# A change to a kernel

A Trainium2 kernel in raw Bass. Each change is traced through the code before it is run; then its result is given, and at the end why.

## The inputs

From the reference program:

~~~python
D_MODEL = 1024
BATCH = 1
SEQ = 256
DEPTH = 1
HEAD_DIM = 64
N_HEADS_MIX = D_MODEL // HEAD_DIM
N_FOX = N_HEADS_MIX // 2
N_MOBA = N_HEADS_MIX - N_FOX
FOX_W = N_FOX * HEAD_DIM
MOBA_W = N_MOBA * HEAD_DIM
IN_COLS = 3 * FOX_W + N_FOX + 3 * MOBA_W
FOX_Q_BLOCK = 128
MOBA_BLOCK = 256
MOBA_TOPK = 3
MOBA_Q_CHUNK = 16
N_BUCKETS = 32
MAX_DISTANCE = 128
N_MEM = 256
N_CROSS_HEADS = 4
CROSS_HEAD_DIM = D_MODEL // N_CROSS_HEADS
N_EXPERTS = 32
TOP_K = 4
D_EXPERT = D_MODEL
SWIGLU_LIMIT = 7.0
SWIGLU_ALPHA = 1.702
EXPERT_BLOCK = 128
DEEPNORM_ALPHA = (2 * DEPTH) ** 0.25
DEEPNORM_BETA = (8 * DEPTH) ** -0.25
LN_EPS = 1e-5
kernel_name = "fox_moba_hymba_deepnorm_moe"
_drawn_inputs = setup_inputs
def setup_inputs(seed: int = 0) -> dict:
    key = jax.random.key(seed)
    ks = jax.random.split(key, 24)
    D, L, F, E = D_MODEL, DEPTH, D_EXPERT, N_EXPERTS
    beta = DEEPNORM_BETA
    def nrm(k, shape, scale):
        return jax.random.normal(k, shape, jnp.float32) * scale
    col_scale = jnp.concatenate([
        jnp.ones((2 * FOX_W,), jnp.float32), jnp.full((FOX_W,), beta, jnp.float32),
        jnp.ones((N_FOX + 2 * MOBA_W,), jnp.float32), jnp.full((MOBA_W,), beta, jnp.float32)])
    return {
        "x": nrm(ks[0], (BATCH, SEQ, D), 1.0),
        "mem": nrm(ks[1], (BATCH, N_MEM, D), 1.0),
        "w_in": nrm(ks[2], (L, D, IN_COLS), D ** -0.5) * col_scale,
        "b_forget": 3.0 + nrm(ks[3], (L, N_FOX), 1.0),
        "w_mix_out": nrm(ks[4], (L, D, D), beta * D ** -0.5),
        "rel_bias": nrm(ks[5], (N_BUCKETS, N_MOBA), 0.5),
        "ln1_g": 1.0 + nrm(ks[6], (L, D), 0.02),
        "ln1_b": nrm(ks[7], (L, D), 0.02),
        "w_cq": nrm(ks[8], (L, D, D), D ** -0.5),
        "w_ck": nrm(ks[9], (L, D, D), D ** -0.5),
        "w_cv": nrm(ks[10], (L, D, D), beta * D ** -0.5),
        "w_co": nrm(ks[11], (L, D, D), beta * D ** -0.5),
        "ln2_g": 1.0 + nrm(ks[12], (L, D), 0.02),
        "ln2_b": nrm(ks[13], (L, D), 0.02),
        "w_router": nrm(ks[14], (L, D, E), D ** -0.5),
        "b_router": nrm(ks[15], (L, E), 0.01),
        "w_gate_up": nrm(ks[16], (L, E, D, 2 * F), beta * D ** -0.5),
        "b_gate_up": nrm(ks[17], (L, E, 2 * F), 0.01),
        "w_down": nrm(ks[18], (L, E, F, D), beta * F ** -0.5),
        "b_down": nrm(ks[19], (L, E, D), 0.01),
        "ln3_g": 1.0 + nrm(ks[20], (L, D), 0.02),
        "ln3_b": nrm(ks[21], (L, D), 0.02),
    }
def setup_inputs(seed=0):
    import zlib
    import numpy as np
    out = dict(_drawn_inputs(seed))
    spreads = {}
    factors = {'rel_bias': 2.713,
     'b_router': 20.811,
     'b_gate_up': 26.391,
     'b_down': 8.0,
     'ln3_g': 8.725,
     'ln3_b': 8.12}
    for name, (base, spread) in spreads.items():
        noise = np.random.default_rng([zlib.crc32(name.encode()), seed]).standard_normal(out[name].shape)
        drawn = base * np.exp(spread * noise) if base else spread * noise
        out[name] = __import__('jax').numpy.asarray(drawn.astype(out[name].dtype))
    for name, factor in factors.items():
        out[name] = (out[name] * factor).astype(out[name].dtype)
    return out
~~~

## The kernel

This version passes the check below. Parts that the changes do not touch are left out, as marked.

~~~python
import math
from contextlib import ExitStack
import numpy as np
import concourse.bass as bass
from concourse import mybir
P = 128
D = 1024
T = 256
TT = T // P
KD = D // P
HD = 64
NFOX = 8
# ... lines 13 to 43 left out
C_IO32 = C_IO64 + CAP
C_EID = C_IO32 + NE
C_BLK = C_EID + 1
C_EPS = C_BLK + 1
# ... lines 48 to 54 stand in the diff
CH = 6
GUC = 4
GUJ = KD // GUC
DNJ = KD // (CH - GUC)
# ... lines 59 to 69 stand in the diff
def t5_bucket(n):
    exact = NBUCKETS // 2
    if n < exact:
        return n
# ... lines 74 to 111 left out
def prefix_jobs():
    order = [("xT", j) for j in range(4)]
    order += [("qf", 0), ("qf", 1), ("fpart", 0), ("t5", 0), ("f", 0)]
    order += [("kf", 0), ("kf", 1)] + [("mT", j) for j in range(4)]
    order += [("vf", 0), ("vf", 1), ("cT", 0)]
    for what, *n in MIXER:
        if what == "p":
            order += [tuple(n)]
            continue
        s = n[0]
        if 0 <= s - 1 < NPAIR:
            order += [("pt", 2 * (s - 1)), ("pt", 2 * (s - 1) + 1)]
        if 0 <= s - 2 < NPAIR:
            order += [("o", s - 2)]
        if s < NPAIR:
            order += [("qk", 2 * s), ("qk", 2 * s + 1)]
    order += [("x1T", tt, h) for tt in range(TT) for h in range(2)]
    for what, *n in CROSS:
        if what == "p":
            order += [tuple(n)]
            continue
        s = n[0]
        order += ([("cqk", s)] if s < NCH else []) + ([("cpt", s - 1)] if 0 <= s - 1 < NCH else [])
        order += [("co", s - 2)] if 0 <= s - 2 < NCH else []
    order += [("gw", 0)]
    jobs = {name: (n % 8, n // 8) for n, name in enumerate(order)}
    count = [len([n for n in range(len(order)) if n % 8 == b]) for b in range(8)]
# ... lines 139 to 142 left out
def hybrid_layer(nc, x, mem, w_in, b_forget, w_mix_out, rel_bias, ln1_g, ln1_b, w_cq, w_ck, w_cv, w_co,
# ... lines 144 to 151 left out
    with ctx:
        ctx.enter_context(nc.allow_non_contiguous_dma("rows of weights, skewed and broadcast rows"))
        def sb(name, shape, dt=f32):
            return ctx.enter_context(nc.sbuf_tensor(name, shape, dt))
        def sem(name):
            return ctx.enter_context(nc.semaphore(name))
        ring = sb("ring", [P, CH, SLOT])
        K = sb("K", [P, NCONST])
        x_nat = sb("x_nat", [P, TT, D])
        reg_a = sb("reg_a", [P, 2048])
# ... lines 162 to 164 left out
        reg_k = sb("reg_k", [P, 2048])
# ... lines 166 to 170 left out
        PT = sb("PT", [P, 2, 512])
        NCt = sb("NCt", [P, 2, 3 * P])
        lncol = sb("lncol", [P, 6, KD])
# ... lines 174 to 209 left out
        lng = [reg_a[:, 0:1024], None, x_nat[:, 0, :]]
        lnb = [reg_a[:, 1024:2048], None, x_nat[:, 1, :]]
        t5row = L[0:NMOBA, 0, 0:3 * P]
        after = L[:, :, :].rearrange("p a b -> p (a b)")
        flat_a = reg_a[:, :]
        rep = K[:, C_MASK:C_MASK + 384].rearrange("p (j t q) -> p j t q", j=2, t=TT)
        repT = flat_a[0:NQ, 1536:2048].rearrange("p (j t) -> p j t", j=2)
        S = after[:, 1024:1280].rearrange("p (t c) -> p t c", t=TT)
        Sg = reg_k[:, 512:1024].rearrange("p (t c) -> p t c", t=TT)
        SgT = reg_k[:, 0:512].rearrange("p (i t) -> p i t", i=2)
# ... lines 220 to 224 left out
        t5t = reg_a[:, :].rearrange("p (h s) -> p h s", h=NMOBA)
        t5rev = t5t[:, :, ::-1]
        mem_nat = reg_a[:, :].rearrange("p (t d) -> p t d", t=2)
        y3 = reg_v
        diag = x_nat[:, :, :].rearrange("p s (k f) -> p s k f", k=KD)
        qT = reg_q[:, 0:2048].rearrange("p (i t) -> p i t", i=NPAIR)
        probsT = [PT[:, 0, 0:3 * P], PT[:, 1, 0:3 * P], NCt[:, 0, :], NCt[:, 1, :]]
        kT = reg_k[:, :].rearrange("p (i t) -> p i t", i=NH // 2)
        qcT = reg_q[:, 0:2048].rearrange("p (i t) -> p i t", i=KD)
        xgT = PT[:, :, :].rearrange("p a b -> p (a b)").rearrange("p (k c) -> p k c", k=KD)
# ... lines 235 to 239 left out
        ocT = reg_k[:, :].rearrange("p (k t) -> p k t", k=KD)
# ... lines 241 to 243 left out
        gbuf = reg_k[:, 1024:1536]
        ubuf = reg_k[:, 1536:2048]
        sig = flat_a[:, 0:512]
        x1 = reg_v
# ... lines 248 to 253 stand in the diff
        t5_dram = nc.dram_tensor("t5_rows", (NMOBA, 3 * P), f32).ap()
        c_dram = nc.dram_tensor("c_rows", (NFOX, T), f32).ap()
        filled = [sem(f"filled{b}") for b in range(8)]
        evacuated = [sem(f"evacuated{b}") for b in range(8)]
# ... lines 258 to 267 left out
        lncol2_in = sem("lncol2_in")
# ... lines 269 to 300 left out
        cand_ready = sem("cand_ready")
        pq_ready = sem("pq_ready")
        tab_done, tab_sb, pos_done, over_done = sem("tab_done"), sem("tab_sb"), sem("pos_done"), sem("over_done")
# ... lines 304 to 311 stand in the diff
        s_ready = sem("s_ready")
        sg_ready = sem("sg_ready")
        bsel_ready = sem("bsel_ready")
        xgTa_done, xgTb_done = sem("xgTa_done"), sem("xgTb_done")
        xgTa_sb, xgTb_sb = sem("xgTa_sb"), sem("xgTb_sb")
        gu_done, gu_read = sem("gu_done"), sem("gu_read")
# ... lines 318 to 342 left out
        def group_tile(g):
            s = GROUPS.index(g) % GSLOTS
            return ring[:, s, :].rearrange("p (k n) -> p k n", n=HALF)
        def wait_group(eng, g):
            n = GROUPS.index(g)
# ... lines 348 to 359 left out
        def chunk_source(e, c):
            if c < GUC:
                w = w_gate_up[0][bass.ds(e, 1), c * GUJ * P:(c + 1) * GUJ * P, :]
                return w.rearrange("o (p j) n -> p (o j) n", p=P)
            w = w_down[0][bass.ds(e, 1), (c - GUC) * DNJ * P:(c - GUC + 1) * DNJ * P, :]
            return w.rearrange("o (p j) n -> p (o j) n", p=P)
# ... lines 366 to 373 stand in the diff
        block = ctx.enter_context(nc.Block())
        @block.sync
        def _(sp):
            def load_small(g):
                if g == "qf":
                    sp.dma_start(K[:, 0:P], consts[:, 0:P]).then_inc(ident_in, 16)
                    sp.dma_start(x_nat[:, 0, :], x[0, 0:P, :]).then_inc(x_in[0], 16)
                    w = group_source(g)
                    for k0, k1, arrived in ((0, 2, first_in[0]), (2, 4, first_in[1]), (4, KD, group_in[0])):
                        sp.dma_start(group_tile(g)[:, k0:k1, :], w[:, k0:k1, :]).then_inc(arrived, 16)
# ... lines 384 to 386 left out
                elif g == "kf":
# ... lines 388 to 390 left out
                elif g == "vf":
                    sp.dma_start(mem_nat, mem[0].rearrange("(t p) d -> p t d", p=P)).then_inc(mem_in, 16)
                elif g == "vm":
                    for i, v in enumerate((ln1_g, ln1_b, ln2_g, ln2_b)):
                        sp.dma_start(lncol[:, i, :], v[0].rearrange("(k p) -> p k", p=P)).then_inc(lncol_in, 16)
                    sp.dma_start(wr[:, :, :], w_router[0].rearrange("(k p) n -> p k n", p=P)).then_inc(router_in, 16)
                    sp.dma_start(brow[:, :], b_router.to_broadcast([P, NE])).then_inc(router_in, 16)
                elif g == "wo0":
                    for i, v in enumerate((ln2_g, ln2_b)):
                        sp.dma_start(lncol[:, 4 + i, :].rearrange("p (c j) -> p c j", j=GUJ),
                                     v[0].rearrange("(c p j) -> p c j", p=P, j=GUJ)).then_inc(lncol2_in, 16)
            for n, g in enumerate(GROUPS):
# ... lines 403 to 408 left out
            def load_chunk(e, c, n):
                sp.dma_start(slot_tile(n, c), chunk_source(e, c)).then_inc(slot_in[n % NSLOT], 16)
            def load_half(n, j, arrived):
                e, c = OPENING[n]
                half = (GUJ if c < GUC else DNJ) // 2
                rows = slice(j * half, (j + 1) * half)
                sp.dma_start(slot_tile(n, c)[:, rows, :], chunk_source(e, c)[:, rows, :]).then_inc(arrived, 16)
            def wait_opening(n):
                e, c = OPENING[n]
                if e > 1:
                    wait_used(c, e + 1)
                elif c == GUC - 1:
                    sp.wait_ge(gu_done, e + 1)
                elif c == CH - 1:
                    sp.wait_ge(y_done, e + 1)
                else:
                    sp.wait_ge(chunks_used, e * (GUC - 1) + c + 1 if c < GUC else 2 * (GUC - 1) + e + 1)
            def wait_used(c, n):
                if c == GUC - 1:
                    sp.wait_ge(gu_done, n)
                elif c == CH - 1:
                    sp.wait_ge(y_done, n)
# ... lines 431 to 439 stand in the diff
                else:
                    wait_filled(sp, ("co" if slot == GSLOTS + 2 else "cqk", NCH - 1))
                if n == 0:
# ... lines 443 to 470 stand in the diff
                    wait_used(c, e)
                    load_chunk(e, c, c)
            for c in range(GUC):
                wait_used(c, NE - 2)
                load_chunk(NE - 2, c, FINAL[0, c])
            for c in range(GUC - 1):
                load_chunk(NE - 1, c, FINAL[1, c])
            wait_used(4, NE - 2)
            load_chunk(NE - 1, 3, FINAL[1, 3])
            wait_used(5, NE - 2)
            load_chunk(NE - 2, 4, FINAL[0, 4])
            wait_used(0, NE - 1)
            load_chunk(NE - 2, 5, FINAL[0, 5])
            for piece, (c, j0, j1) in zip(piece_in, PIECES):
                if j0 == 0:
                    wait_used(c - 3, NE - 1)
                sp.dma_start(slot_tile(FINAL[1, c], c)[:, j0:j1, :], chunk_source(NE - 1, c)[:, j0:j1, :]).then_inc(piece, 16)
# ... lines 488 to 491 left out
            with sp.If(pairs > 0):
                sp.wait_ge(y_done, NE)
                with sp.Fori(0, pairs * 2) as m:
                    e = sp.value_load(ctl[0:1, bass.ds(m, 1)], min_val=0, max_val=NE - 1)
                    for c in range(CH):
                        wait_used(c, m + NE)
                        load_chunk(e, c, c)
# ... lines 499 to 504 left out
        def _(pool):
# ... lines 506 to 509 left out
            def normalise(h, wid):
                pool.wait_ge(rsum_ready, h + 1)
                for tt, (a, b) in enumerate(wid):
                    last = nc.gpsimd.tensor_scalar(L[:, h % 4, a:b], L[:, h % 4, a:b],
                                                   rsums[:, h, tt:tt + 1], None, ALU.mult)
                last.then_inc(probs_ready, 1)
            def gain_and_bias(i, dst, tag):
                pool.wait_ge(ln_in[i], 32)
                for tt in range(TT):
                    wait_filled(pool, (tag, tt, 1))
                    nc.gpsimd.tensor_tensor(dst[:, tt, :], dst[:, tt, :], lng[i], ALU.mult).then_inc(gained, 1)
                    pool.wait_ge(gained, TT * i + tt + 1)
                    nc.gpsimd.tensor_tensor(dst[:, tt, :], dst[:, tt, :], lnb[i], ALU.add).then_inc(ln_out, 1)
# ... lines 523 to 525 left out
            nc.gpsimd.tensor_tensor(decay0, decay1[:, :, 0:P], diagonal, ALU.add)
            nc.gpsimd.tensor_tensor(decay1[:, :, P:T], decay1[:, :, P:T], diagonal, ALU.add).then_inc(decay_ready, 1)
# ... lines 528 to 532 left out
            for i in range(2):
                last = nc.gpsimd.tensor_tensor(gbw[:, i, :, :], wr[:, :, :],
                                               lncol[:, 2 + i, :].rearrange("p (k e) -> p k e", e=1).to_broadcast([P, KD, NE]),
                                               ALU.mult)
# ... lines 537 to 543 stand in the diff
                    lncol[:, 2 + i, :].rearrange("p (k f) -> p k f", f=1).to_broadcast([P, KD, P]), ALU.mult)
            last.then_inc(diag_ready, 1)
            pool.wait_ge(ln_in[2], 32)
            pool.wait_ge(xhat3_ready, 1)
            cols = slice(HALF, D)
            nc.gpsimd.tensor_tensor(y3[:, 0, cols], y3[:, 0, cols], lng[2][:, cols], ALU.mult).then_inc(gained3_pool, 1)
            pool.wait_ge(gained3_pool, 1)
            nc.gpsimd.tensor_tensor(y3[:, 0, cols], y3[:, 0, cols], lnb[2][:, cols], ALU.add).then_inc(biased_pool, 1)
            cols = slice(0, HALF)
            pool.wait_ge(gained3, 2)
            nc.gpsimd.tensor_tensor(y3[:, 1, cols], y3[:, 1, cols], lnb[2][:, cols], ALU.add).then_inc(biased_pool, 1)
        @block.scalar
        def _(act):
# ... lines 557 to 561 left out
            def copy(name, dst, src=None, scale=1.0):
                wait_filled(act, name)
                evac(nc.scalar.activation(dst, B(name)[:, :] if src is None else src, ACT.Copy, scale=scale), name)
            def two(name):
                return B(name)[:, :].rearrange("p (a t) -> p a t", a=2)
            act.dma_start(x_nat[:, 1, :], x[0, P:2 * P, :]).then_inc(x_in[1], 16)
# ... lines 568 to 575 left out
            chain(nc.scalar.activation(fz[:, 2, :], fz[:, 1, :], ACT.Exp, scale=-1.0))
            nc.scalar.activation(fz[:, 3, :], fz[:, 2, :], ACT.Ln, bias=1.0).then_inc(fl_ready, 1)
# ... lines 578 to 587 left out
            def evac_projection(g, j):
                if g == "qm":
                    copy((g, j), qT[:, 4 + 2 * j:6 + 2 * j, :], two((g, j)), HD ** -0.5)
                elif (g, j) == ("vm", 0):
                    copy((g, j), reg_v[:, 0, HALF:D])
                elif g[:2] == "cv":
                    c = int(g[2]) * HALF
                    copy((g, j), vc[:, j, c:c + HALF])
                elif g[:2] == "cq" and j == 0:
                    i = 4 * int(g[2])
                    copy((g, j), qcT[:, i:i + 2, :], B((g, j))[:, :].rearrange("p (a t) -> p a t", a=2), CHD ** -0.5)
            def exps(h, wid, src=None):
                act.wait_ge(logits_max, h + 1)
                for tt, (a, b) in enumerate(wid):
                    s = L[:, h % 4, a:b] if src is None else src[:, a:b]
                    last = nc.scalar.activation(L[:, h % 4, a:b], s, ACT.Exp, bias=negmax[:, h, tt:tt + 1],
# ... lines 604 to 625 left out
            def std(i, tt):
                act.wait_ge(var_ready, TT * i + tt + 1)
                nc.scalar.activation(rstd[:, i, tt, 0:1], mv[:, i, tt, 1:2], ACT.Sqrt,
                                     bias=K[:, C_EPS:C_EPS + 1]).then_inc(std_ready, 1)
            def xT_copy(tag, i, tt):
                name = (tag, tt, 0)
                wait_filled(act, name)
                for k in range(4):
                    last = nc.scalar.activation(reg_b[:, k, tt * P:(tt + 1) * P], B(name)[:, k * P:(k + 1) * P],
                                                ACT.Identity, scale=lncol[:, i, k:k + 1], bias=lncol[:, i + 1, k:k + 1])
# ... lines 636 to 642 left out
            nc.scalar.activation(x1[:, 1, HALF:D], x1[:, 1, HALF:D], ACT.Identity, scale=rstd[:, 0, 1, 1:2],
                                 bias=nmr[:, 1:2]).then_inc(xhat_act, 1)
# ... lines 645 to 665 left out
            def normalise(tt, half):
# ... lines 667 to 669 left out
                nc.scalar.activation(x2hat[:, tt, cols], x1[:, tt, cols], ACT.Identity, scale=rstd[:, 1, tt, 1:2],
                                     bias=nmr[:, tt:tt + 1]).then_inc(x2hat_ready, 1)
# ... lines 672 to 684 left out
            for tt in range(TT):
                last = nc.scalar.activation(E[:, tt, :], lg[:, tt, :], ACT.Exp, bias=ntop[:, tt:tt + 1])
# ... lines 687 to 690 left out
            def evac_xgT(half, m):
                act.wait_ge((xgTa_done, xgTb_done)[half], m)
                for j in range(4):
                    k = 4 * half + j
                    last = nc.scalar.activation(xgT[:, k, :], (xy_ps, tr_ps)[half][:, j * P:(j + 1) * P], ACT.Identity,
# ... lines 696 to 703 stand in the diff
                    nc.scalar.activation(sig, gbuf, ACT.Sigmoid, scale=SW_ALPHA).then_inc(sig_ready, 1)
                    if i == 0:
                        act.wait_ge(sgT_done, p + 1)
                        nc.scalar.activation(SgT[:, :, :], xy_ps[:, :].rearrange("p (i t) -> p i t", i=2),
                                             ACT.Copy).then_inc(sgT_sb, 1)
                    elif not last:
                        evac_xgT(1, p + 2)
                        evac_xgT(0, p + 2)
                    act.wait_ge(hT_done, p * 2 + (i + 1))
                    nc.scalar.activation(hT_last if last and i == 1 else hT, tr_ps[:, :], ACT.Copy).then_inc(hT_sb, 1)
            for i in range(2):
                act.wait_ge(g_ready, i + 1)
                nc.scalar.activation(sig, gbuf, ACT.Sigmoid, scale=SW_ALPHA).then_inc(sig_ready, 1)
                if i == 0:
                    act.wait_ge(sgT_done, 1)
                    nc.scalar.activation(SgT[:, :, :], xy_ps[:, :].rearrange("p (i t) -> p i t", i=2),
                                         ACT.Copy).then_inc(sgT_sb, 1)
                act.wait_ge(hT_done, i + 1)
                nc.scalar.activation(hT, tr_ps[:, :], ACT.Copy).then_inc(hT_sb, 1)
            evac_xgT(0, 2)
            evac_xgT(1, 2)
# ... lines 725 to 729 left out
            with act.If(extra > 0):
                evac_xgT(1, NE // 2 + 1)
                evac_xgT(0, NE // 2 + 1)
# ... lines 733 to 737 left out
            def normalise3(tt, half):
                std(2, tt)
                act.wait_ge(nmr3_ready, tt + 1)
                nc.scalar.activation(y3[:, 0, HALF:D] if tt == 0 else acc[tt][half][:, :], acc[tt][half][:, :], ACT.Identity,
                                     scale=rstd[:, 2, tt, 1:2], bias=nmr[:, tt:tt + 1]).then_inc(xhat3_ready, 1)
# ... lines 743 to 749 left out
        def _(dve):
# ... lines 751 to 755 left out
            def copy(name, dst, src=None):
                wait_filled(dve, name)
                evac(nc.vector.tensor_copy(dst, B(name)[:, :] if src is None else src), name)
# ... lines 759 to 767 left out
            evac(nc.vector.tensor_scalar(fz[:, 0, :], B(("f", 0))[0:NFOX, 0:T], bf[:, 0:1], None, ALU.add), ("f", 0))
            wait_evacuated(dve, ("f", 0))
            nc.vector.scalar_tensor_tensor(out=fz[:, 1, :], in0=fz[:, 0, :], scalar=-1.0, in1=fz[:, 0, :],
                                           op0=ALU.mult, op1=ALU.max).then_inc(fz_ready, 1)
# ... lines 772 to 776 left out
            nc.vector.tensor_tensor_scan(c8[0:NFOX, P:3 * P], K[0:NFOX, C_ONE:C_ONE + 1].to_broadcast([NFOX, T]),
                                         fz[:, 2, :], 0.0, ALU.mult, ALU.subtract).then_inc(c8_ready, 1)
# ... lines 779 to 785 left out
            evac(nc.vector.tensor_scalar(ccol[:, :, :], B(name)[:, 0:T].rearrange("p (a h) -> p a h", a=TT)[:, :, 0:NFOX],
                                         -1.0, None, ALU.mult), name)
            def evac_projection(g, j):
                if g == "km":
                    copy((g, j), kT[:, 4 + 2 * j:6 + 2 * j, :], two((g, j)))
                elif (g, j) == ("vm", 1):
                    copy((g, j), reg_v[:, 1, HALF:D])
                elif g[:2] == "ck":
                    i = 4 * int(g[2]) + 2 * j
                    copy((g, j), kcT[:, i:i + 2, :], two((g, j)))
                elif g[:2] == "cq" and j == 1:
                    i = 4 * int(g[2]) + 2
                    wait_filled(dve, (g, j))
                    evac(nc.vector.tensor_scalar(qcT[:, i:i + 2, :], two((g, j)), CHD ** -0.5, None, ALU.mult), (g, j))
# ... lines 800 to 850 left out
            def residual(i, src, dst, groups, tag):
                for tt in range(TT):
# ... lines 853 to 857 left out
                    if tt == 1:
                        nc.vector.tensor_scalar(nmr[:, tt:tt + 1], mv[:, i, tt, 0:1], rstd[:, i, tt, 1:2], -1.0,
                                                ALU.mult, ALU.mult).then_inc(nmr1_ready, 1)
                    for half in range(2 - tt):
                        cols = slice(half * HALF, (half + 1) * HALF)
                        nc.vector.tensor_scalar(dst[:, tt, cols], dst[:, tt, cols], mv[:, i, tt, 0:1], rstd[:, i, tt, 1:2],
                                                ALU.subtract, ALU.mult).then_inc(xhat_ready, 1)
# ... lines 865 to 876 left out
            for what, *item in CROSS:
# ... lines 878 to 881 left out
                if 1 <= h <= NCH:
# ... lines 883 to 885 left out
                    for tt in range(TT):
                        tile = L[:, (NH + h - 1) % 4, tt * NMEM:(tt + 1) * NMEM]
                        last = nc.vector.tensor_scalar(tile, tile, rsums[:, NH + h - 1, tt:tt + 1], None, ALU.mult)
# ... lines 889 to 895 left out
            nc.vector.tensor_reduce(out=gsum2[:, :, :], in_=gbw[:, :, :, :].rearrange("p s k e -> p s e k"), op=ALU.add,
# ... lines 897 to 901 left out
            evac(nc.vector.tensor_tensor(brow[:, :], B(name)[:, NE:2 * NE], brow[:, :], ALU.add), name)
            wait_evacuated(dve, name)
            def scaled(tt):
                inverse_std(1, tt)
                chain(nc.vector.tensor_scalar(nmr[:, tt:tt + 1], mv[:, 1, tt, 0:1], rstd[:, 1, tt, 1:2], -1.0,
                                              ALU.mult, ALU.mult))
                nc.vector.scalar_tensor_tensor(out=lgb[:, tt, :], in0=gcol[:, :], scalar=nmr[:, tt:tt + 1], in1=brow[:, :],
                                               op0=ALU.mult, op1=ALU.add).then_inc(nmr_ready, 1)
# ... lines 910 to 914 left out
            def logits(tt):
# ... lines 916 to 918 left out
                evac(nc.vector.scalar_tensor_tensor(out=lg[:, tt, :], in0=B(name)[:, 0:NE], scalar=rstd[:, 1, tt, 1:2],
                                                    in1=lgb[:, tt, :], op0=ALU.mult, op1=ALU.add), name)
                wait_evacuated(dve, name)
                chain(nc.vector.max(top[:, tt, :], lg[:, tt, :]))
            def mask(tt):
# ... lines 924 to 930 left out
                nc.vector.tensor_reduce(out=M[:, tt, :], in_=eq4[:, tt, :, :].rearrange("p j e -> p e j"), op=ALU.add,
                                        axis=AX).then_inc(mask_ready, 1)
            def ranks(tt):
# ... lines 934 to 936 left out
                evac(nc.vector.tensor_tensor(RK[:, tt, 0:NE], B(name)[:, 0:NE], M[:, tt, :], ALU.mult), name)
# ... lines 938 to 949 left out
            def places(dst, p, gates, tiles=range(TT)):
                for i in range(2):
                    for tt in tiles:
                        rk = RK[:, tt, bass.ds(p * 2 + i, 1)]
                        if gates:
                            last = nc.vector.tensor_scalar(
                                dst[:, tt, i * P:(i + 1) * P].rearrange("p (h c) -> p h c", h=2),
                                io64.rearrange("p (h c) -> p h c", h=1).to_broadcast([P, 2, CAP]), rk,
                                GT[:, tt, bass.ds(p * 2 + i, 1)], ALU.is_equal, ALU.mult)
# ... lines 959 to 961 left out
            def select(i, step):
                nc.vector.tensor_scalar(bsel[:, i, :], K[:, C_HM:C_HM + P], SEL[:, bass.ds(step, 1)], None,
                                        ALU.mult).then_inc(bsel_ready, 1)
# ... lines 965 to 971 left out
            scaled(1)
            logits(1)
            nc.vector.tensor_scalar(ntop[:, :], top[:, :, 0], -1.0, None, ALU.mult).then_inc(ntop_ready, 1)
# ... lines 975 to 980 stand in the diff
                                                      op0=ALU.mult, op1=ALU.mult, accum_out=gsum[:, tt, 0:1])
            chain(last)
            chain(nc.vector.reciprocal(gsum[:, :, 1], gsum[:, :, 0]))
            for tt in range(TT):
                last = nc.vector.tensor_scalar(GT[:, tt, 0:NE], E[:, tt, :], gsum[:, tt, 1:2], None, ALU.mult)
            chain(last)
            def scaled_residual():
                dve.wait_ge(h_ready, 2 * BASE_PAIR + 1)
                for half in range(2):
# ... lines 990 to 993 left out
                    for tt in range(TT):
                        last = nc.vector.tensor_tensor(scaled_x2[tt], xy_ps[:, :], x2hat[:, tt, cols], ALU.mult)
                    last.then_inc(scaled_ready, 1)
            def further_blocks():
                dve.wait_ge(tab_done, 1)
                nc.vector.tensor_copy(repT[:, :, :], xy_ps[0:NQ, :].rearrange("p (j t) -> p j t", j=2)).then_inc(tab_sb, 1)
# ... lines 1000 to 1005 left out
                chain(nc.vector.tensor_copy(cand[:, 2:3], xy_ps[0:NQ, 0:1]))
                nc.vector.tensor_scalar(Pq[:, :], K[0:NQ, C_IO32:C_IO32 + MAXX], cand[:, 2:3], cand[:, 1:2],
                                        ALU.is_equal, ALU.mult).then_inc(pq_ready, 1)
                dve.wait_ge(over_done, 1)
                ov = xy_ps
# ... lines 1011 to 1015 left out
                nc.vector.tensor_scalar(ctl[:, MAXX:MAXX + 1], ov[0:1, 6 * MAXX:6 * MAXX + 1], 0.5, 0.25,
                                        ALU.mult, ALU.add).then_inc(tables_ready, 1)
# ... lines 1018 to 1022 left out
            dve.wait_ge(chunks_used, GUC - 1)
            places(Sg, 0, True).then_inc(sg_ready, 1)
            def swiglu(p, i, banks=(gate_ps, up_ps)):
                n1 = p * 2 + (i + 1)
                dve.wait_ge(gu_done, n1)
# ... lines 1028 to 1032 left out
                nc.vector.tensor_tensor(gbuf, gbuf, sig, ALU.mult).then_inc(gs_ready, 1)
                dve.wait_ge(gs_ready, n1)
                dve.wait_ge(gu_read, n1)
                nc.vector.scalar_tensor_tensor(out=ubuf, in0=ubuf, scalar=1.0, in1=gbuf,
                                               op0=ALU.add, op1=ALU.mult).then_inc(h_ready, 1)
# ... lines 1038 to 1040 left out
            for i in range(2):
                dve.wait_ge(y_done, i + 1)
                nc.vector.tensor_copy(ysb[:, i, :], xy_ps[:, :]).then_inc(y_sb, 1)
                if i == 0:
                    places(Sg, 1, True).then_inc(sg_ready, 1)
            def pair(p, with_base=False):
                for i in range(2):
# ... lines 1048 to 1057 left out
                    nc.vector.tensor_copy(ysb[:, i, :], xy_ps[:, :]).then_inc(y_sb, 1)
            with dve.Fori(1, BASE_PAIR) as p:
                pair(p)
            pair(BASE_PAIR, with_base=True)
            with dve.Fori(BASE_PAIR + 1, NE // 2 - 1) as p:
# ... lines 1063 to 1068 left out
            for i, ps in enumerate((xy_ps, tr_ps)):
# ... lines 1070 to 1081 left out
            def scales3(tt):
                inverse_std(2, tt)
                nc.vector.tensor_scalar(nmr[:, tt:tt + 1], mv[:, 2, tt, 0:1], rstd[:, 2, tt, 1:2], -1.0,
                                        ALU.mult, ALU.mult).then_inc(nmr3_ready, 1)
            def gain3(tt, half):
                cols = slice(half * HALF, (half + 1) * HALF)
                nc.vector.scalar_tensor_tensor(out=acc[tt][half][:, :], in0=acc[tt][half][:, :], scalar=mv[:, 2, tt, 0:1],
                                               in1=lng[2][:, cols], op0=ALU.subtract, op1=ALU.mult).then_inc(gained3, 1)
            def scale_and_bias3(tt, half, n):
                cols = slice(half * HALF, (half + 1) * HALF)
                dve.wait_ge(gained3, n)
                nc.vector.scalar_tensor_tensor(out=y3[:, tt, cols], in0=acc[tt][half][:, :], scalar=rstd[:, 2, tt, 1:2],
                                               in1=lnb[2][:, cols], op0=ALU.mult, op1=ALU.add).then_inc(biased, 1)
# ... lines 1095 to 1110 left out
            nc.vector.tensor_tensor(y3[:, 1, cols], acc[1][0][:, :], lng[2][:, cols], ALU.mult).then_inc(gained3, 1)
# ... lines 1112 to 1114 left out
        def _(pe):
# ... lines 1116 to 1291 left out
            def normed_arrived(tag):
                def arrived(k):
# ... lines 1294 to 1378 left out
            def gather(half, tiles=range(TT)):
                for tt in tiles:
                    for j in range(4):
                        k = 4 * half + j
                        d = (k // GUJ) * GUJ * P + k % GUJ
                        last = mm((xy_ps, tr_ps)[half][:, j * P:(j + 1) * P], x2hat[:, tt, d:d + GUJ * (P - 1) + 1:GUJ],
                                  S[:, tt, :], start=(tt == 0 and j == 0), stop=(tt == TT - 1), skip_group_check=True)
                if TT - 1 in tiles:
                    last.then_inc((xgTa_done, xgTb_done)[half], 1)
# ... lines 1388 to 1396 left out
                6: [lambda: rank(0)]})
            transpose_residual(1, 1)
            wait_evacuated(pe, ("router", 0))
# ... lines 1400 to 1409 stand in the diff
                for half in range(2):
                    rows = slice(4 * half, 4 * half + 4)
                    if half > 0:
                        pe.wait_ge(scaled_ready, half)
                    mm(xy_ps[:, :], one, diag[:, 0, rows, :].rearrange("p k f -> p (k f)"),
# ... lines 1415 to 1423 left out
                for j in range(2):
                    for tt in range(TT):
                        last = nc.tensor.transpose(xy_ps[0:NQ, j * T + tt * P:j * T + (tt + 1) * P], rep[:, j, tt, :], ident)
                last.then_inc(tab_done, 1)
                pe.wait_ge(cand_ready, 1)
                mm(xy_ps[0:NQ, 0:1], K[0:NQ, C_STR:C_STR + NQ], cand[:, 1:2], start=True, stop=True).then_inc(pos_done, 1)
# ... lines 1430 to 1436 left out
                for j in range(2):
                    for tt in range(TT):
                        c = (2 * j + tt) * MAXX
                        mm(xy_ps[:, c:c + MAXX], repT[:, j, tt * P:(tt + 1) * P], Pq[:, :], start=True, stop=True)
                mm(xy_ps[:, 4 * MAXX:5 * MAXX], K[0:NQ, C_SEL:C_SEL + P], Pq[:, :], start=True, stop=True)
                mm(xy_ps[0:1, 5 * MAXX:6 * MAXX], K[0:NQ, C_EID:C_EID + 1], Pq[:, :], start=True, stop=True)
                mm(xy_ps[0:1, 6 * MAXX:6 * MAXX + 1], K[0:NQ, C_ONE:C_ONE + 1], cand[:, 1:2],
                   start=True, stop=True).then_inc(over_done, 1)
            def scatter(i, opens=False, tiles=range(TT)):
                for tt in tiles:
                    for half in range(2):
                        rows = slice(half * CAP, (half + 1) * CAP)
                        last = mm(acc[tt][half][:, :], SgT[rows, i, tt * P:(tt + 1) * P], ysb[rows, i, :],
                                  start=opens, stop=False, skip_group_check=True)
                    yield last
            def scattered(i, opens=False, tiles=range(TT)):
                for _ in scatter(i, opens, tiles):
                    pass
            def biases(n, i, banks=(gate_ps, up_ps), opens=True):
                if not (type(n) is int and n < 2):
                    pe.wait_ge(gu_read, n)
                pe.wait_ge(bsel_ready, n + 1)
                for g, ps in enumerate(banks):
                    rows = slice(g * 2 * NE, (g + 1) * 2 * NE)
                    mm(ps[:, :], bsel[rows, i, :], bgu[rows, :], start=opens, stop=False, skip_group_check=True)
            def chunk(p, i, c, stage):
# ... lines 1463 to 1489 stand in the diff
                            col = c0 + half * HALF
# ... lines 1491 to 1511 stand in the diff
                        for half in range(2):
# ... lines 1513 to 1521 stand in the diff
                pe.wait_ge(h_ready, n1)
                for j in range(4):
                    last = nc.tensor.transpose(tr_ps[:, j * P:(j + 1) * P], ubuf[:, j:j + DNJ * (P - 1) + 1:DNJ], ident)
                last.then_inc(hT_done, 1)
            def down(p, i, stage):
                for k in range(KD):
                    c, j = GUC + k // DNJ, k % DNJ
# ... lines 1529 to 1531 left out
                    for half in range(2):
                        last = mm(xy_ps[half * CAP:(half + 1) * CAP, :], hT[:, a:a + CAP],
# ... lines 1534 to 1538 left out
            def first_pair():
                def scatter_columns():
                    pe.wait_ge(sg_ready, 1)
                    for i in range(2):
                        for tt in range(TT):
                            done = nc.tensor.transpose(xy_ps[:, i * T + tt * P:i * T + (tt + 1) * P],
# ... lines 1545 to 1547 left out
                def small_products():
                    scatter_columns()
                    transpose_h(1)
                    biases(1, 1, acc[0], opens=False)
                gate_up(0, 1, "open", acc[0], {2: small_products}, opens=True)
# ... lines 1553 to 1556 left out
                pe.wait_ge(y_sb, 1)
                scattered(0, True)
                pe.wait_ge(s_ready, 2)
                gather(0)
# ... lines 1561 to 1567 stand in the diff
                    c, j = GUC + k // DNJ, k % DNJ
                    if j == 0:
                        w = chunk(p, i, c, "final") if i == 0 else slot_tile(FINAL[i, c], c)
                    if i == 1:
                        for piece, (pc, j0, _) in zip(piece_in, PIECES):
# ... lines 1573 to 1583 left out
            def final_pair(p):
                gate_up(p, 0, "final")
                pe.wait_ge(y_sb, p * 2)
                scattered(1)
                pe.wait_ge(sg_ready, p + 1)
                for i in range(2):
                    for tt in range(TT):
# ... lines 1591 to 1597 stand in the diff
                pe.wait_ge(sgT_sb, p + 1)
                pe.wait_ge(hT_sb, p * 2 + 1)
                final_down(p, 0, xy_ps, hT, lambda: transpose_h(p * 2 + 2))
                def first_scatter():
# ... lines 1602 to 1604 left out
                final_down(p, 1, tr_ps, hT_last, first_scatter)
# ... lines 1606 to 1609 left out
            def pair(p, stage, with_base=False):
# ... lines 1611 to 1616 left out
                    pe.wait_ge(tables_ready, 1)
                pe.wait_ge(sg_ready, p + 1)
                for i in range(2):
                    for tt in range(TT):
# ... lines 1621 to 1627 stand in the diff
                pe.wait_ge(hT_sb, p * 2 + 1)
                down(p, 0, stage)
                gate_up(p, 1, stage)
                pe.wait_ge(s_ready, p + 2)
                gather(1)
# ... lines 1633 to 1642 stand in the diff
                    pe.wait_ge(y_sb, p * 2 + 2)
                    for done in scatter(1):
                        pass
                    done.then_inc(further_done, 1)
            wait_evacuated(pe, ("rT", 0, 1))
            wait_evacuated(pe, ("rpart", 0))
            rank_of_first_tile()
            pe.wait_ge(bgu_in, 64)
            biases(0, 0)
# ... lines 1652 to 1659 stand in the diff
            for p in range(1, OPEN):
                pair(p, "open")
            with pe.Fori(OPEN, BASE_PAIR) as p:
                pair(p, "loop")
            pair(BASE_PAIR, "loop", with_base=True)
            with pe.Fori(BASE_PAIR + 1, NE // 2 - 1) as p:
# ... lines 1666 to 1669 left out
            with pe.If(extra > 0):
                pe.wait_ge(s_ready, NE // 2 + 1)
                gather(1)
                gather(0)
# ... lines 1674 to 1689 left out
~~~

## The check

Each version is built for the chip and then run in the instruction-level simulator with its race detector on. The run must end, and the outputs must be finite and agree with the reference within bounds. A version can fail by a data race, a semaphore race, a deadlock, NaN or inf, wrong values, a read of memory that it has not written, or a refusal by the build. The simulator fills memory that was never written with NaN and refuses most reads of bytes that still belong to an earlier tile.

## Change 1, to the kernel above

~~~diff
--- before.py
+++ after.py
@@ -48,7 +48,7 @@
 C_STK = C_EPS + 1
 C_HM = C_STK + NE
 NCONST = C_HM + P
-BASE_PAIR = 6
+BASE_PAIR = 10
 GROUPS = ["qf", "kf", "vf", "qm", "km", "vm", "ck0", "ck1", "cv0", "wo0",
           "wo1", "cv1", "cq0", "cq1", "co0", "co1"]
 GSLOTS = 6
@@ -59,11 +59,10 @@
 SLOT = GUJ * 2 * F
 ORDER = [4, 0, 1, 5, 6, 7, 8, 2, 3]
 NSLOT = len(ORDER)
-OPEN = 2 * NSLOT // CH
-OPENING = ([(i, c) for i in range(2) for c in range(GUC) if (i, c) != (0, 0)]
-           + [(i, c) for i in range(2) for c in range(GUC, CH)]
+OPEN = 5
+OPENING = ([(1, 3), (0, 1), (0, 2), (0, 3), (1, 0), (1, 1), (1, 2), (0, 4), (0, 5), (1, 4), (1, 5)]
            + [(e, c) for e in range(2, OPEN * 2) for c in range(CH)])
-RINGED = OPEN * 2 * CH // NSLOT - OPEN * 2
+OPENED = [len(range(n, len(OPENING), NSLOT)) for n in range(NSLOT)]
 FINAL = {(0, 0): 0, (0, 1): 1, (0, 2): 2, (0, 3): 3, (1, 0): 6, (1, 1): 7, (1, 2): 8, (1, 3): 4,
          (0, 4): 5, (0, 5): 0, (1, 4): 1, (1, 5): 2}
 PIECES = [(4, 0, 2), (4, 2, 4), (5, 0, 2), (5, 2, 3), (5, 3, 4)]
@@ -248,6 +247,7 @@
         x2hat = reg_v
         scaled_x2 = (gbuf, sig)
         ident = K[:, C_ID:C_ID + P]
+        lent = {(0, 0): reg_a[:, :], (0, 1): reg_k[:, :], (1, 6): x_nat[:, :, :].rearrange("p a d -> p (a d)")}
         bank = [ctx.enter_context(nc.psum_tensor(f"bank{b}", [P, HALF], f32)) for b in range(8)]
         gate_ps, up_ps, xy_ps, tr_ps = bank[0], bank[1], bank[2], bank[3]
         acc = [[bank[4], bank[5]], [bank[6], bank[7]]]
@@ -304,8 +304,9 @@
         tables_ready = sem("tables_ready")
         moe_zeroed = sem("moe_zeroed")
         slot_in = [sem(f"slot_in{n}") for n in range(NSLOT)]
-        lent_in = [sem(f"lent_in{k}") for k in range(3)]
-        ahead_in = [sem(f"ahead_in{k}") for k in range(3)]
+        lent_in = {at: sem(f"lent_in{at[0]}_{at[1]}") for at in lent}
+        ahead_in = [sem(f"ahead_in{k}") for k in range(5)]
+        xg1_act, xg1_dve = sem("xg1_act"), sem("xg1_dve")
         opened = sem("opened")
         piece_in = [sem(f"piece_in{j}") for j in range(len(PIECES))]
         chunks_used = sem("chunks_used")
@@ -366,8 +367,6 @@
         def rows_of(flat, c):
             return flat.rearrange("p (j n) -> p j n", j=GUJ if c < GUC else DNJ)
         far = [reg_q[:, :], reg_bc[:, :, :, :].rearrange("p a k t -> p (a k t)"), reg_kv[:, :]]
-        lent = [x_nat[:, :, :].rearrange("p (j a) d -> p j (a d)", j=1), reg_a[:, :].rearrange("p (j n) -> p j n", j=1),
-                reg_k[:, :].rearrange("p (j n) -> p j n", j=1)]
         def slot_tile(n, c):
             s = ORDER[n % NSLOT]
             return rows_of(ring[:, s, :] if s < GSLOTS else far[s - GSLOTS], c)
@@ -431,9 +430,9 @@
                 else:
                     counted = c + 1 if c < GUC else c
                     sp.wait_ge(chunks_used, n * (CH - 2) + (counted - (CH - 2)))
-            def load_lent(k, of, arrived):
-                e, c = of
-                sp.dma_start(lent[k], chunk_source(e, c)[:, k % GUJ:k % GUJ + 1, :]).then_inc(arrived, 16)
+            def load_lent(e, k):
+                sp.dma_start(lent[e, k].rearrange("p (j n) -> p j n", j=1),
+                             chunk_source(e, k // GUJ)[:, k % GUJ:k % GUJ + 1, :]).then_inc(lent_in[e, k], 16)
             for n, slot in enumerate(ORDER):
                 if slot < GSLOTS:
                     wait_filled(sp, ([g for g in GROUPS if GROUPS.index(g) % GSLOTS == slot][-1], 1))
@@ -443,28 +442,31 @@
                     load_half(0, 1, slot_in[0])
                     load_half(NSLOT, 0, ahead_in[0])
                     wait_evacuated(sp, ("wo1", 1))
-                    load_lent(0, (0, 0), lent_in[0])
+                    load_lent(1, 6)
                     sp.wait_ge(ln_out, TT)
-                    load_lent(1, (0, 0), lent_in[1])
+                    load_lent(0, 0)
                     continue
                 if n == NSLOT - 1:
-                    load_lent(2, (0, 1), lent_in[2])
+                    load_lent(0, 1)
                 load_chunk(*OPENING[n], n)
-            sp.wait_ge(opened, 1)
-            load_half(NSLOT + 1, 0, ahead_in[1])
-            sp.wait_ge(opened, 2)
-            load_half(NSLOT + 1, 1, slot_in[1])
-            sp.wait_ge(opened, 3)
-            load_half(NSLOT + 2, 0, ahead_in[2])
-            sp.wait_ge(opened, 4)
-            load_half(NSLOT + 2, 1, slot_in[2])
-            sp.wait_ge(opened, 5)
+            for n in (1, 2, 3):
+                for j in range(2):
+                    sp.wait_ge(opened, 2 * n - 1 + j)
+                    load_half(NSLOT + n, j, slot_in[n] if j else ahead_in[n])
+            sp.wait_ge(opened, 7)
+            load_half(NSLOT + 4, 0, ahead_in[4])
+            wait_opening(4)
+            load_half(NSLOT + 4, 1, slot_in[4])
+            for n in (5, 6):
+                wait_opening(n)
+                load_chunk(*OPENING[NSLOT + n], NSLOT + n)
+            wait_opening(0)
             load_half(NSLOT, 1, slot_in[0])
-            for n in range(NSLOT + 3, len(OPENING)):
+            for n in range(NSLOT + 7, len(OPENING)):
                 wait_opening(n - NSLOT)
                 load_chunk(*OPENING[n], n)
             for c in range(CH):
-                wait_opening(3 * NSLOT + c)
+                wait_opening((OPENED[c] - 1) * NSLOT + c)
                 load_chunk(OPEN * 2, c, c)
             with sp.Fori(OPEN * 2 + 1, NE - 2) as e:
                 for c in range(CH):
@@ -537,7 +539,7 @@
             last.then_inc(gw_ready, 1)
             wait_filled(pool, ("rpart", 1))
             nc.gpsimd.memset(bdn, 0.0).then_inc(moe_zeroed, 1)
-            pool.wait_ge(gu_done, 1)
+            pool.wait_ge(gu_done, 2 * BASE_PAIR - 1)
             for i in range(2):
                 last = nc.gpsimd.tensor_tensor(
                     diag[:, i, :, :], K[:, C_AID:C_AID + P].rearrange("p (k f) -> p k f", k=1).to_broadcast([P, KD, P]),
@@ -696,8 +698,10 @@
                                                 scale=lncol[:, 4, k:k + 1], bias=lncol[:, 5, k:k + 1])
                 last.then_inc((xgTa_sb, xgTb_sb)[half], 1)
             act.wait_ge(lncol2_in, 32)
-            evac_xgT(1, 1)
-            evac_xgT(0, 1)
+            for k in (2, 0, 4, 6):
+                act.wait_ge((xgTa_done, xgTb_done)[k // 4], 1)
+                nc.scalar.activation(xgT[:, k, :], (xy_ps, tr_ps)[k // 4][:, k % 4 * P:(k % 4 + 1) * P], ACT.Identity,
+                                     scale=lncol[:, 4, k:k + 1], bias=lncol[:, 5, k:k + 1]).then_inc(xg1_act, 1)
             def pair(p, last=False):
                 for i in range(2):
                     act.wait_ge(g_ready, p * 2 + (i + 1))
@@ -975,6 +979,11 @@
             mask(1)
             ranks(1)
             places(S, 0, False, (1,)).then_inc(s_ready, 1)
+            dve.wait_ge(lncol2_in, 32)
+            for k in (3, 1, 5, 7):
+                dve.wait_ge((xgTa_done, xgTb_done)[k // 4], 1)
+                nc.vector.tensor_scalar(xgT[:, k, :], (xy_ps, tr_ps)[k // 4][:, k % 4 * P:(k % 4 + 1) * P],
+                                        lncol[:, 4, k:k + 1], lncol[:, 5, k:k + 1], ALU.mult, ALU.add).then_inc(xg1_dve, 1)
             dve.wait_ge(gexp_ready, 1)
             for tt in range(TT):
                 last = nc.vector.scalar_tensor_tensor(out=E[:, tt, :], in0=E[:, tt, :], scalar=1.0, in1=M[:, tt, :],
@@ -1400,10 +1409,10 @@
             wait_evacuated(pe, ("rank", 0))
             pe.wait_ge(s_tile0_ready, 1)
             pe.wait_ge(x2hat_ready, 2)
-            gather(1, (0,))
+            gather(0, (0,))
             router_part(1, 1)
             router(1)
-            gather(0, (0,))
+            gather(1, (0,))
             def base(p):
                 pe.wait_ge(diag_ready, 1)
                 pe.wait_ge(y_sb, p * 2)
@@ -1463,27 +1472,30 @@
                 if stage == "open":
                     n = OPENING.index((p * 2 + i, c))
                     loads = n // NSLOT + 1
-                    if NSLOT <= n < NSLOT + 3:
+                    if NSLOT <= n < NSLOT + len(ahead_in):
                         pe.wait_ge(ahead_in[n - NSLOT], 16)
                 elif stage == "loop":
-                    n, loads = c, p * 2 + (i + 1 + RINGED)
+                    n, loads = c, p * 2 + (i + 1 + OPENED[c] - OPEN * 2)
                 elif stage == "final":
                     n = FINAL[i, c]
-                    loads = len(range(n, len(OPENING), NSLOT)) + 1
+                    loads = OPENED[n] + 1
                     if n < CH:
                         loads += NE - 2 - OPEN * 2 + ((i, c) == (0, 5))
                 else:
-                    n, loads = c, p * 2 + (i + 1 + RINGED + (1 if c < 1 else 0) - 1)
+                    n, loads = c, p * 2 + (i + 1 + OPENED[c] - OPEN * 2 + (1 if c < 1 else 0) - 1)
                 pe.wait_ge(slot_in[n % NSLOT], loads * 16)
                 return slot_tile(n, c)
             def gate_up(p, i, stage, banks=(gate_ps, up_ps), behind={}, opens=False):
                 if i == 0:
-                    pe.wait_ge(xgTa_sb, p + 1)
+                    pe.wait_ge(xgTa_sb, p)
                 for k in range(KD):
                     if i == 0 and k == KD // 2:
-                        pe.wait_ge(xgTb_sb, p + 1)
+                        pe.wait_ge(xgTb_sb, p)
                     c, j = k // GUJ, k % GUJ
-                    if j == 0:
+                    if type(p) is int and (p * 2 + i, k) in lent:
+                        pe.wait_ge(lent_in[p * 2 + i, k], 16)
+                        w = lent[p * 2 + i, k].rearrange("p (j n) -> p j n", j=1)
+                    elif j == 0 or type(p) is int and (p * 2 + i, k - 1) in lent:
                         w = chunk(p, i, c, stage)
                     for ps, c0 in zip(banks, (0, F)):
                         for half in range(2):
@@ -1491,21 +1503,23 @@
                             last = mm(ps[half * CAP:(half + 1) * CAP, :], xgT[:, k, i * CAP:(i + 1) * CAP],
                                       w[:, j, col:col + HALF], start=(opens and k == 0), stop=(k == KD - 1),
                                       skip_group_check=True)
+                    if (i, k, opens) == (1, 0, True):
+                        last.then_inc(opened, 1)
                     if j == GUJ - 1 and k < KD - 1:
                         last.then_inc(chunks_used, 1)
                         if c in behind:
                             behind[c]()
                 last.then_inc(gu_done, 1)
             def first_gate_up():
-                pe.wait_ge(xgTb_sb, 1)
-                order = (4, 5, 6, 7, 3, 2, 0, 1)
+                order = (2, 3, 4, 5, 6, 7, 1, 0)
                 for k in order:
-                    if k == 3:
-                        pe.wait_ge(xgTa_sb, 1)
+                    for n, evacuations in enumerate(((2, 0, 4, 6), (3, 1, 5, 7))):
+                        if k in evacuations:
+                            pe.wait_ge((xg1_act, xg1_dve)[n], evacuations.index(k) + 1)
                     c, j = k // GUJ, k % GUJ
-                    if k < 3:
-                        pe.wait_ge(lent_in[k], 16)
-                        w = lent[k][:, 0, :]
+                    if (0, k) in lent:
+                        pe.wait_ge(lent_in[0, k], 16)
+                        w = lent[0, k]
                     else:
                         w = chunk(0, 0, c, "open")[:, j, :]
                     for ps, c0 in zip((gate_ps, up_ps), (0, F)):
@@ -1513,9 +1527,9 @@
                             col = c0 + half * HALF
                             last = mm(ps[half * CAP:(half + 1) * CAP, :], xgT[:, k, 0:CAP],
                                       w[:, col:col + HALF], start=False, stop=(k == order[-1]), skip_group_check=True)
-                    if k >= 3:
+                    if k > 1:
                         last.then_inc(opened, 1)
-                    elif k == 2:
+                    elif k == 1:
                         last.then_inc(chunks_used, GUC - 1)
                 last.then_inc(gu_done, 1)
             def transpose_h(n1):
@@ -1561,7 +1575,7 @@
                 biases(2, 0)
                 pe.wait_ge(hT_sb, 2)
                 gather(1)
-                pe.wait_ge(xgTa_sb, 2)
+                pe.wait_ge(xgTa_sb, 1)
                 down(0, 1, "open")
             def final_down(p, i, ps, h, between):
                 for k in range(KD):
@@ -1591,7 +1605,7 @@
                         done = nc.tensor.transpose(xy_ps[:, i * T + tt * P:i * T + (tt + 1) * P],
                                                    Sg[:, tt, i * P:(i + 1) * P], ident)
                 done.then_inc(sgT_done, 1)
-                pe.wait_ge(xgTb_sb, p + 1)
+                pe.wait_ge(xgTb_sb, p)
                 transpose_h(p * 2 + 1)
                 biases(p * 2 + 1, 1)
                 gate_up(p, 1, "final")
@@ -1621,7 +1635,7 @@
                         done = nc.tensor.transpose(xy_ps[:, i * T + tt * P:i * T + (tt + 1) * P],
                                                    Sg[:, tt, i * P:(i + 1) * P], ident)
                 done.then_inc(sgT_done, 1)
-                pe.wait_ge(xgTb_sb, p + 1)
+                pe.wait_ge(xgTb_sb, p)
                 transpose_h(p * 2 + 1)
                 biases(p * 2 + 1, 1)
                 pe.wait_ge(sgT_sb, p + 1)
@@ -1633,10 +1647,10 @@
                 pe.wait_ge(y_sb, p * 2 + 1)
                 scattered(0)
                 gather(0)
-                pe.wait_ge(xgTb_sb, p + 2)
+                pe.wait_ge(xgTb_sb, p + 1)
                 transpose_h(p * 2 + 2)
                 biases(p * 2 + 2, 0)
-                pe.wait_ge(xgTa_sb, p + 2)
+                pe.wait_ge(xgTa_sb, p + 1)
                 pe.wait_ge(hT_sb, p * 2 + 2)
                 down(p, 1, stage)
                 if stage == "further":
@@ -1652,8 +1666,8 @@
             rank(1)
             pe.wait_ge(s_ready, 1)
             pe.wait_ge(x2hat_ready, 4)
+            gather(0, (1,))
             gather(1, (1,))
-            gather(0, (1,))
             for b in range(8):
                 pe.wait_ge(evacuated[b], USES[b])
             first_pair()
~~~

### Trace

1. The hunks in order.
- `BASE_PAIR` goes from 6 to 10. `OPEN` becomes 5, `OPENING` is reordered, and `OPENED` replaces `RINGED`.
- `lent` becomes a dict: (0,0) in `reg_a`, (0,1) in `reg_k`, (1,6) in `x_nat`. There are five `ahead_in`, and `xg1_act` and `xg1_dve` are new.
- Sync: `load_lent`, the half loads gated on `opened`, and the wait before expert `OPEN * 2` are rewritten.
- Pool: the `diag` write (into `x_nat`) waits for `gu_done` at 19.
- Scalar: the first `evac_xgT` pair is replaced by k = 2, 0, 4, 6. Vector gains k = 3, 1, 5, 7. Both read `xy_ps` (bank 2) and `tr_ps` (bank 3).
- Tensor: the gather order is swapped, the `chunk` counts, `gate_up` and `first_gate_up` change, and every `xgTa_sb` and `xgTb_sb` threshold drops by one.

2. Slot counts. GUJ = 2, DNJ = 4, NSLOT = 9.
- `OPENING` has 11 + 8 × 6 = 59 entries, and 59 = 6 × 9 + 5. So OPENED is 7 for slots 0 to 4 and 6 for slots 5 to 8.
- Expert 10, chunk c, is load OPENED[c] + 1 of slot c. The loop formula at p = 5, i = 0 gives 10 + 1 + OPENED[c] − 10, which agrees.
- In the final stage, slot 1 has 7 loads plus experts 10 to 29 (20 loads) plus 1, which is 28. The formula gives 8 + 30 − 10 = 28.
- `wait_opening((OPENED[c] - 1) * NSLOT + c)` names n = 54 to 58 for c = 0 to 4 and n = 50 for c = 5. These are the last opening tenants of those slots.
- The counts hold.

3. Is slot 0 overwritten early?
- Entry 0 is (1,3), of which only row 1 is loaded, by `load_half(0, 1, slot_in[0])`. Entry 9 is (1,4), and its rows 0:2 of four fill the first half of the slot, which is the unused row 0 of (1,3).
- Row k = 6 of expert 1 comes from `lent[1, 6]`. At k = 7 the test `(p * 2 + i, k - 1) in lent` calls `chunk`, which waits for `slot_in[0]` at 16. At k = 6, j = 0 indexes the one-row view legally.
- The second half of entry 9 follows `wait_opening(0)`, which is `gu_done` at 2, after the k = 7 matmuls.

4. The `opened` counts.
- `first_gate_up` increments after k = 2, 3, 4, 5, 6, 7, giving values 1 to 6.
- Slot 1 holds (0,1). Its row 0 (k = 2) is free at 1 and its row 1 at 2. The loop waits at `2 * n - 1 + j`, which is 1 and 2 for n = 1, 3 and 4 for n = 2, and 5 and 6 for n = 3.
- Value 7 comes from `(i, k, opens) == (1, 0, True)`, which is row 0 of (1,0) in slot 4.
- `wait_opening(4)` asks for `chunks_used` at 4: 3 from k = 1 of `first_gate_up`, plus 1 after k = 1 of expert 1.
- The Trainium skill, TensorE: Matmul & The Clock Gate, states that matmuls start and end in program order, so each value names one matmul. No slot is refilled under a reader.

5. The lent buffers.
- `lent[0, 1]` is k = 1 of expert 0 in `reg_k`, read in `first_gate_up`. k = 2 now comes from slot 1. All eight k rows have a source.
- `Sg`, `SgT`, `gbuf` and `ubuf` alias `reg_k`. Vector writes `Sg` behind `dve.wait_ge(chunks_used, GUC - 1)`, and that increment of 3 sits on k = 1, the last reader of `reg_k`.
- `reg_a` is read at k = 0, whose last matmul carries `gu_done`. `sig` is written after `g_ready`, downstream of `dve.wait_ge(gu_done, n1)`.
- `x_nat` is read in expert 1's `gate_up` (`gu_done` 2), and `diag` is written at `gu_done` 19, before `base` at pair 10 waits on `diag_ready`.
- Each load keeps the guard its buffer had before the change.

6. The lowered thresholds. The removed `evac_xgT(1, 1)` and `evac_xgT(0, 1)` took with them one increment each of `xgTb_sb` and `xgTa_sb`. Evacuation m now brings the semaphore to m − 1, so every printed wait drops by one correctly. In `first_gate_up` each k waits on `xg1_act` or `xg1_dve` at its index plus one, so `xgT` is written before it is read. Lines 1553 to 1556 and 1674 to 1689 are left out, and any further waits there cannot be checked.

7. Can ScalarE and VectorE read one PSUM bank together?
- After `gather(0, (1,))`, `last.then_inc(xgTa_done, 1)` fires.
- Scalar passes `act.wait_ge(xgTa_done, 1)` and reads `xy_ps[:, 256:384]` (k = 2), then `xy_ps[:, 0:128]` (k = 0).
- Vector, having just incremented `s_ready`, passes `dve.wait_ge(xgTa_done, 1)` and reads `xy_ps[:, 384:512]` (k = 3), then `xy_ps[:, 128:256]` (k = 1).
- Both read bank 2 on all 128 partitions, so all four quadrants are shared.
- The same increment releases both engines. Scalar does not wait on `xg1_dve`, and Vector does not wait on `xg1_act`; only Tensor waits on those.
- After `xgTb_done` reaches 1 the pattern repeats on bank 3: Scalar reads columns 0:128 and 256:384, Vector reads 128:256 and 384:512.
- The Trainium skill, PSUM — Partial Sum Buffer, states that two different engines on one bank and quadrant at once raise `PSUM_COLLISION`. It includes a ScalarE read with a VectorE read, and disjoint columns, and says colliding readers mostly get wrong data.
- Before the change ScalarE alone read these banks for `xgT`. The disjoint columns give no protection, and no line orders the two readers.

8. The remaining places.
- `tensor_scalar` takes one PSUM tensor input and two fp32 pointer scalars from `lncol`, guarded by `dve.wait_ge(lncol2_in, 32)`. These operands are legal.
- The new Vector wait cannot close a cycle. Tensor's gathers need `s_ready` 1 and `x2hat_ready` 4, and the following `evacuated[b]` waits come after `xgTb_done` fires. Whether a Vector evacuation stands after the new loop does not matter, since the loop is released by the gathers.
- The swapped gathers each keep `start` on tt = 0, j = 0 of their own bank. Lines 1388 to 1396, just before these gathers, are left out.
- Later writes into banks 2 and 3 by Tensor come after it has waited on all eight `xg1` increments.

9. Weighing. The ring counts, the `opened` gates, the lent buffers and the lowered thresholds all close on printed lines. The one open fault is in step 7: unordered ScalarE and VectorE reads of bank 2, then bank 3, released by the same semaphore increment. The missing order is in the program on every schedule, and it is met at the first expert gather, before any output is formed. The forecast is a PSUM bank conflict reported as a data race. The remaining doubt is whether the detector counts two readers of one bank.

Verdict before the run: it fails with a data race (chance of passing: 27 in 100).

### Result

The version failed with a data race.

~~~text
PsumBankConflict: PSUM bank conflict (core 0): Activation READ(bank2) and the earlier DVE READ(bank2) both use PSUM bank 2, partitions 0-31, and nothing orders them: the earlier instruction is DVE instruction #190 and engine Activation is only synchronized with DVE instructions through #188.
Prior Instruction I-1238 : DVE TensorScalarPtr wait:S[xgTa_done]>=1 out=[dt.float32@PT_set+128:[[1024, 128], [1, 128]]] in=[dt.float32@bank2_set+128:[[512, 128], [1, 128]], dt.float32@lncol_set+33:[[48, 128], [1, 1]], dt.float32@lncol_set+41:[[48, 128], [1, 1]]] op0=AluOpType.mult reverse0=False op1=AluOpType.add reverse1=False apply_transpose=False is_tensor_scalar_addr=False is_scalar_tensor_tensor=False is_tensor_tensor_scan=False negate_second_output=False  update:S[xg1_dve]++1
Current Instruction I-724 : ACT Activation wait:S[xgTa_done]>=1 out=[dt.float32@PT_set+256:[[1024, 128], [1, 128]]] in=[dt.float32@bank2_set+256:[[512, 128], [1, 128]], dt.float32@lncol_set+42:[[48, 128], [1, 1]], dt.float32@lncol_set+34:[[48, 128], [1, 1]], 0] func=ActivationFunctionType.Identity  update:S[xg1_act]++1
~~~

## Trying a fix

Step 7 found this: Activation's bank 2 read at offset 256 (k = 2) is unordered against DVE instruction #190 at offset 128 (k = 1), Activation being synchronized only through #188. Bank 3 has the same slip. Giving each bank one reader cures both and keeps two engines evacuating.

~~~diff
--- before.py
+++ after.py
@@ -699,5 +699,5 @@
                 last.then_inc((xgTa_sb, xgTb_sb)[half], 1)
             act.wait_ge(lncol2_in, 32)
-            for k in (2, 0, 4, 6):
+            for k in (2, 3, 1, 0):
                 act.wait_ge((xgTa_done, xgTb_done)[k // 4], 1)
                 nc.scalar.activation(xgT[:, k, :], (xy_ps, tr_ps)[k // 4][:, k % 4 * P:(k % 4 + 1) * P], ACT.Identity,
@@ -981,5 +981,5 @@
             places(S, 0, False, (1,)).then_inc(s_ready, 1)
             dve.wait_ge(lncol2_in, 32)
-            for k in (3, 1, 5, 7):
+            for k in (4, 5, 6, 7):
                 dve.wait_ge((xgTa_done, xgTb_done)[k // 4], 1)
                 nc.vector.tensor_scalar(xgT[:, k, :], (xy_ps, tr_ps)[k // 4][:, k % 4 * P:(k % 4 + 1) * P],
@@ -1514,5 +1514,5 @@
                 order = (2, 3, 4, 5, 6, 7, 1, 0)
                 for k in order:
-                    for n, evacuations in enumerate(((2, 0, 4, 6), (3, 1, 5, 7))):
+                    for n, evacuations in enumerate(((2, 3, 1, 0), (4, 5, 6, 7))):
                         if k in evacuations:
                             pe.wait_ge((xg1_act, xg1_dve)[n], evacuations.index(k) + 1)
~~~

Scalar now reads only bank 2 and Vector only bank 3. The Tensor tuples match both orders, and k = 7 and k = 0 still wait for counts of 4 before either bank is rewritten. Each engine waits for a gather that Tensor finishes without these evacuations, so no cycle appears. The remaining risk is a fault hidden later, such as a left-out wait on the lowered semaphores or a buffer use tied to the moved base pair. A pass is likely. Chance of passing: 84 in 100.

The patched version passed the check.

The run confirms that one reader per bank removes the reported conflict, and the check found no second fault behind it. The claim above that the counts of 4 are met before either bank is rewritten rests on left-out lines of `first_pair`, where the call of `first_gate_up` is not printed. It did not test the bank 3 half alone, and the patched version was not run on a chip. The patch cures the fault and adds no semaphore wait. It gives up Vector's share of bank 2: its evacuations now all stand behind `xgTb_done`, while Scalar takes all four from bank 2.

## Why change 1 failed

Two engines must not use one PSUM bank and quadrant at once, two readers and disjoint columns included. The rule is in the message and in the Trainium skill, PSUM — Partial Sum Buffer. Before the change `evac_xgT` ran on ScalarE alone, so these reads followed one another on one engine. A chip could be harmed wherever the two reads overlap in time (not run): that page states that such a collision raises an error and that colliding readers mostly get wrong data.

The trace in hindsight. Step 7 decided it, and it holds. The result settles the doubt in step 9: the detector does count two readers of one bank. The patched version keeps the slot counts, `opened` gates, lent buffers and lowered thresholds of steps 2 to 6, and it passed with them in the simulator. The repeat on bank 3 was not reported and is absent from the patched version. Step 5 rested partly on left-out lines (`g_ready` following `gu_done`), step 6 declared its unchecked waits, and step 8's last claim, on later writes into banks 2 and 3, rested on left-out lines of `first_pair`, where the call of `first_gate_up` is not printed.

To carry over. When two of TensorE, ScalarE and VectorE use PSUM, as in an evacuation split between ScalarE and VectorE, list the bank and quadrant that each engine reads or writes. Check that any two accesses by different engines to a shared bank and quadrant are ordered, by a semaphore directly or through another engine. Disjoint columns and read-only access do not make the sharing safe.
